# A change to a kernel

A Trainium2 kernel in Tile. Each change is traced through the code before it is run; then its result is given, and at the end why.

## The inputs

From the reference program:

~~~python
D_MODEL = 1024
BATCH = 1
SEQ = 256
DEPTH = 2
RET_HEADS = 4
RET_DK = 64
RET_DV = 128
RET_CHUNK = 128
ROPE_BASE = 10000.0
POOL_GROUPS = 4
POOL_DIM = 128
POOL_WINDOWS = (2, 4, 8, 16)
GDN_HEADS = 4
GDN_DK = 128
GDN_DV = 128
GDN_CONV = 4
GDN_CHUNK = 64
BRANCH_W = 512
N_BRANCH = 3
MOE_GROUPS = 4
MOE_EXPERTS_PER_GROUP = 4
MOE_TOP_K = 2
MOE_HIDDEN = 512
N_EXPERTS = MOE_GROUPS * MOE_EXPERTS_PER_GROUP
DEEPNORM_ALPHA = (2 * DEPTH) ** 0.25
DEEPNORM_BETA = (8 * DEPTH) ** -0.25
LN_EPS = 1e-5
RMS_EPS = 1e-6
IN_SIZES = (RET_HEADS * RET_DK, RET_HEADS * RET_DK, RET_HEADS * RET_DV, RET_HEADS * RET_DV,
            POOL_GROUPS * POOL_DIM,
            GDN_HEADS * GDN_DK, GDN_HEADS * GDN_DK, GDN_HEADS * GDN_DV, GDN_HEADS * GDN_DV,
            GDN_HEADS, GDN_HEADS,
            N_BRANCH * D_MODEL)
IN_COLS = sum(IN_SIZES)
kernel_name = "hybrid_retention_pool_gdn_hiermoe_deepnorm"
~~~

The reference program's inputs, by name, type and shape:

~~~text
x: float32 [1, 256, 1024]
w_in: float32 [2, 1024, 7176]
pool_w: float32 [2, 4, 128, 128]
pool_scale: float32 [2, 512]
conv_w: float32 [2, 4, 1536]
A_log: float32 [2, 4]
dt_bias: float32 [2, 4]
gdn_norm_w: float32 [2, 128]
w_branch: float32 [2, 3, 512, 1024]
w_out: float32 [2, 1024, 1024]
ln1_g: float32 [2, 1024]
ln1_b: float32 [2, 1024]
router_coarse_w: float32 [2, 1024, 4]
router_coarse_b: float32 [2, 4]
router_fine_w: float32 [2, 1024, 16]
router_fine_b: float32 [2, 16]
w_gate: float32 [2, 16, 1024, 512]
w_up: float32 [2, 16, 1024, 512]
w_down: float32 [2, 16, 512, 1024]
ln2_g: float32 [2, 1024]
ln2_b: float32 [2, 1024]
~~~

## The kernel

This version passes the check below. Parts that the changes do not touch are left out, as marked.

~~~python
import math
from contextlib import ExitStack
import numpy as np
import concourse.bass as bass
import concourse.tile as tile
from concourse import mybir
from concourse._compat import with_exitstack
F32 = mybir.dt.float32
F32R = mybir.dt.float32r
I32 = mybir.dt.int32
BF16 = mybir.dt.bfloat16
AF = mybir.ActivationFunctionType
ALU = mybir.AluOpType
AX = mybir.AxisListType
ET = mybir.EngineType
PSUM = bass.MemoryType.PSUM
P = 128
T = 256
D = 1024
DEPTH = 2
ALPHA = (2 * DEPTH) ** 0.25
LN_EPS = 1e-5
RMS_EPS = 1e-6
WINDOWS = (2, 4, 8, 16)
SLOTS = 32
NE = 16
BIG = 1e30
WIDE = P + SLOTS
COL = {"rqk": 0, "rv": 512, "rg": 1024, "pu": 1536, "gq": 2048, "gk": 2560, "gv": 3072, "gz": 3584,
       "ba": 4096, "gate": 4104}
GROUPS = (0, 2, 1, 3)
CONST = {}
CONST_W = 0
# ... lines 34 to 37 left out
FIRST_W = CONST["iota"][0]
# ... lines 39 to 48 left out
    def put(name, a):
        o, w = CONST[name]
        c[:, o:o + w] = np.asarray(a, np.float64).reshape(P, w)
# ... lines 52 to 86 left out
def trunk(ctx: ExitStack, tc: tile.TileContext, x, w_in, pool_w, pool_scale, conv_w, A_log, dt_bias, gdn_norm_w,
# ... lines 88 to 91 left out
    cpool = ctx.enter_context(tc.tile_pool(name="cpool", bufs=1))
    pool = ctx.enter_context(tc.tile_pool(name="pool", bufs=1))
    pa = ctx.enter_context(tc.tile_pool(name="pa", bufs=4, space=PSUM))
    pt = ctx.enter_context(tc.tile_pool(name="pt", bufs=3, space=PSUM))
    pg_ = ctx.enter_context(tc.tile_pool(name="pg", bufs=1, space=PSUM))
    uid = [0]
    def mk(shape, tag, dt=F32, bufs=1, pool_=None):
        uid[0] += 1
        return (pool_ or pool).tile(shape, dt, tag=tag, name=f"{tag}_{uid[0]}", bufs=bufs)
    def ps_a():
        return mk([P, 512], "a", bufs=4, pool_=pa)
    turn = [0]
    def ps_t():
        turn[0] += 1
        if turn[0] % 4 == 0:
            return mk([P, 512], "g", bufs=1, pool_=pg_)
        return mk([P, 512], "t", bufs=3, pool_=pt)
    def ps4():
        return ps_t().rearrange("p (h i) -> p h i", h=4)
    def ps2():
        return ps_t().rearrange("p (h i) -> p h i", h=2)
    def page(tag, dt=F32, bufs=1, n=1024):
        return mk([P, n], tag, dt, bufs)
    def h4(t):
        return t.rearrange("p (h i) -> p h i", h=4)
    def bh4(t):
        return t.rearrange("p (b h i) -> p b h i", b=2, h=4)
    def dump(name, ap):
        if name in dbg:
            nc.gpsimd.dma_start(dbg[name], ap)
    def small(tag, shape, dt=F32, bufs=1):
        return mk(shape, "s_" + tag, dt, bufs)
    xt = cpool.tile([P, 2, D], F32, name="xt")
    cst = cpool.tile([P, DENSE_0], F32, name="cst")
    R = [mk([P, 2048], f"R{i}") for i in range(5)]
# ... lines 127 to 137 left out
    def nxt(slots):
        slots.append(slots.pop(0))
        return slots[-1]
    def slots(dt):
        return [mk([P, 2048], n, dt) for n in ("X1", "X2", "W0", "W1")]
    def C(name):
        o, w = CONST[name]
        if o < DENSE_0:
            return cst[:, o:o + w]
        if o < DENSE_1:
            return Mb[8][:, o - DENSE_0:o - DENSE_0 + w]
        return Mb[9][:, o - DENSE_1:o - DENSE_1 + w]
    ident, lt, maskd, tri, ones = C("ident"), C("lt"), C("maskd"), C("tri"), C("ones")
# ... lines 151 to 158 left out
    chan = cpool.tile([P, 104], F32, name="chan")
    trib = cpool.tile([P, P], BF16, name="trib")
    onesb = cpool.tile([P, P], BF16, name="onesb")
    def load_prep():
        nc.sync.dma_start(cst[:, FIRST_W:], consts[:, FIRST_W:DENSE_0])
        prep = page("zs", bufs=2, n=512)
        nc.sync.dma_start(prep[0:96, 0:P], conv_w.rearrange("l i (c p) -> (l i c) p", p=P))
        nc.sync.dma_start(prep[96:104, 0:P], pool_scale.rearrange("l (g p) -> (l g) p", p=P))
        pch = ps_t()
        nc.vector.memset(onesb, 1.0)
        nc.tensor.transpose(pch[:, 0:104], prep[0:104, 0:P], ident[0:104, 0:104])
        nc.vector.tensor_copy(chan, pch[:, 0:104])
    ring = R[1:] + R[:1]
    def pieces(src, cond=None, slot=None):
        r = slot
        if r is None:
            r = ring.pop(0)
            ring.append(r)
        views, parts, at = [], [], 0
        for piece in r if type(r) is tuple else (r,):
            k = piece.shape[1] * src.shape[1] // 2048
            views.append(piece.rearrange("p (a b) -> p a b", a=k))
            parts.append(src[:, at:at + k, :])
            at += k
        def issue():
            for v, part in zip(views, parts):
                nc.sync.dma_start(v, part, **({} if cond is None else {"cond": cond}))
        return views, issue
    def unit(src):
        views, issue = pieces(src)
        issue()
        return views[0]
    def kp(ap2):
        return ap2.rearrange("(k p) c -> p k c", p=P)
    last_pow, last_eps = [None], [None]
    def rstd_of(src_var, n, eps, tag, tag_v=None):
        ve = small(tag_v or tag + "v", [P, n])
        last_eps[0] = nc.vector.tensor_scalar_add(ve, src_var, eps)
        r = small(tag, [P, n])
        last_pow[0] = nc.gpsimd.tensor_tensor(r, ve, C("mhalf")[:, 0:n], op=ALU.pow)
        return r
    def moments(b, halves):
        st = small("lnst", [P, 2, 6], bufs=2)
        mv = small("lnmv", [P, 2], bufs=2)
        for c in range(2):
            nc.vector.bn_stats(st[:, c, :], halves[c])
        nc.vector.bn_aggr(mv, st)
        return mv, rstd_of(mv[:, 1:2], 1, LN_EPS, *(("w1", "e2") if b else ("lnr", "lnrv")))
    def normalize(b, halves, mv, r, g_bc, b_bc, on_dve=(0, 1)):
# ... lines 208 to 217 left out
        for s, src in parts:
            nc.vector.scalar_tensor_tensor(xt[:, b, s], src, mv[:, 0:1], g_bc[:, s], op0=ALU.subtract, op1=ALU.mult)
        for s, src in parts:
            nc.vector.scalar_tensor_tensor(xt[:, b, s], xt[:, b, s], r, b_bc[:, s], op0=ALU.mult, op1=ALU.add)
    def bcast(t, src, n):
        nc.gpsimd.dma_start(t[:, 0:n], src.to_broadcast([P, n]))
        return t[:, 0:n]
    def transpose_rows(src, b, evac, after=None):
        s = src.rearrange("p (k c) -> p k c", k=8)
        for q in range(2):
            p = ps4()
            with tc.issue_after(after.ins) if after else ExitStack():
                for j in range(4):
                    done = nc.tensor.transpose(p[:, j, :], s[:, 4 * q + j, :], ident)
            after = done
            evac(p, slice(4 * q, 4 * q + 4), slice(b * P, (b + 1) * P))
        return done
    def split_evac(hi, lo):
        def f(p, ks, ts_):
            nc.scalar.copy(hi[:, ks, ts_], p)
            nc.vector.tensor_sub(lo[:, ks, ts_], p, hi[:, ks, ts_])
        return f
    def split_w(src, n=None):
        wh = nxt(whs)
        wl = nxt(wls)
        h, lo = (wh, wl) if n is None else (w.rearrange("p (k n) -> p k n", n=n) for w in (wh, wl))
        nc.scalar.copy(h, src)
        nc.vector.tensor_sub(lo, src, h)
        return wh, wl
    def mm3(acc, hi, lo, wh, wl, first, last):
        nc.tensor.matmul(acc, hi, wh, start=first, stop=False)
        nc.tensor.matmul(acc, lo, wh, start=False, stop=False)
        nc.tensor.matmul(acc, hi, wl, start=False, stop=last)
    def mh(t):
        return t[:, None, :].to_broadcast([P, 4, P])
    def flat(v):
        return v.rearrange("p a b -> p (a b)")
    tbs = [slice(0, P), slice(P, T)]
    for l in range(DEPTH):
# ... lines 257 to 260 left out
        done = None
        for b in range(2):
            done = transpose_rows(xt[:, b, :], b, split_evac(xh, xl), done)
        def proj(c0):
            acc = [ps_a(), ps_a()]
            for hf in range(2):
                u = lead.pop() if lead else unit(kp(w_in[l])[:, 4 * hf:4 * hf + 4, c0:c0 + 512])
                for q in range(2):
                    wh, wl = split_w(flat(u[:, 2 * q:2 * q + 2, :]))
                    for kk in range(2):
                        k = 4 * hf + 2 * q + kk
                        s = slice(kk * 512, kk * 512 + 512)
                        for b in range(2):
                            mm3(acc[b], xh[:, k, tbs[b]], xl[:, k, tbs[b]], wh[:, s], wl[:, s], k == 0, k == 7)
            return acc
        def gdn_conv(which, ci, cv):
            acc = proj(COL[which])
            tok = nxt(toks).rearrange("p (b c) -> p b c", b=2)
# ... lines 279 to 293 left out
                    def w(i):
                        c = l * 48 + i * 12 + ci * 4 + h
                        return chan[:, c:c + 1]
# ... lines 297 to 302 left out
        K = gdn_conv("gk", 1, h4(Mb[0][:, 0:1024]))
        Q = gdn_conv("gq", 0, h4(Mb[0][:, 1024:2048]))
        V = gdn_conv("gv", 2, h4(Mb[5][:, 0:1024]))
        def sm(tag, shape=None):
            return small(tag, shape or [P, 2, 4])
        wba = sm("wsm", [P, 8, 32])
# ... lines 309 to 328 left out
        def bc2(t):
            return t[:, None, :].to_broadcast([P, 2, 4])
# ... lines 331 to 350 left out
        for s, src in ((0, K), (1, Q)):
# ... lines 352 to 360 left out
        for hh in range(2):
# ... lines 362 to 374 left out
        U, E = bh4(Mb[1][:, 0:1024]), bh4(Mb[1][:, 1024:2048])
# ... lines 376 to 431 left out
        Ud, X, row, tmp = (page(t, bufs=2, n=512)[:, 0:P].rearrange("p (u i) -> p u i", u=8)
                           for t in ("t2", "t2", "zs", "zs"))
# ... lines 434 to 472 left out
        WT = bh4(Mb[0][:, 0:1024])
        UU = U
# ... lines 475 to 484 left out
        GO = bh4(Mb[5][:, 0:1024])
# ... lines 486 to 522 left out
        def new_y():
            return mk([P, 4, T], "yh", F32R), mk([P, 4, T], "yl", F32R)
        def lift(r, yh, yl):
# ... lines 526 to 550 left out
            return None if first else done
        def transpose_y(src, b, yh, yl):
            p = ps4()
            for h in range(4):
                nc.tensor.transpose(p[:, h, :], src[:, h, :], ident)
            nc.scalar.copy(yh[:, :, tbs[b]], p)
            nc.vector.tensor_sub(yl[:, :, tbs[b]], p, yh[:, :, tbs[b]])
        acc = proj(COL["rqk"])
        rtok = nxt(toks).rearrange("p (b c) -> p b c", b=2)
        for b in range(2):
            nc.scalar.copy(rtok[:, b, :], acc[b])
        acc = proj(COL["rv"])
        rv = bh4(Mb[7][:, 0:1024])
        for b in range(2):
            nc.scalar.copy(rv[:, b], h4(acc[b]))
        rot = Mb[6][:, 0:1024].rearrange("p (b c) -> p b c", b=2)
        qkT = Mb[6][:, 1024:2048].rearrange("p (j t) -> p j t", j=4)
        for b in range(2):
            src = rtok[:, b, :].rearrange("p (h s f) -> p h s f", h=8, s=2)
            dst = rot[:, b, :].rearrange("p (h s f) -> p h s f", h=8, s=2)
            xc = page("t2", bufs=2, n=512).rearrange("p (h s f) -> p h s f", h=8, s=2)
            xs = page("t2", bufs=2, n=512).rearrange("p (h s f) -> p h s f", h=8, s=2)
            nc.gpsimd.tensor_mul(xc, src, cosb[:, b, None, None, :].to_broadcast([P, 8, 2, 32]))
            (nc.vector if b else nc.gpsimd).tensor_mul(xs, src, sinb[:, b, None, None, :].to_broadcast([P, 8, 2, 32]))
            nc.vector.tensor_sub(dst[:, :, 0, :], xc[:, :, 0, :], xs[:, :, 1, :])
            nc.vector.tensor_add(dst[:, :, 1, :], xs[:, :, 0, :], xc[:, :, 1, :])
            p = ps4()
            for j in range(4):
                nc.tensor.transpose(p[:, j, :], rot[:, b, j * P:(j + 1) * P], ident)
            nc.scalar.copy(qkT[:, :, tbs[b]], p)
        nc.vector.tensor_scalar_mul(oss, oss, 1.0 / P)
        orr = rstd_of(oss.rearrange("p b h -> p (b h)"), 8, RMS_EPS, "orr")
# ... lines 583 to 585 left out
        sc1 = h4(page("t2", bufs=2, n=512))
        for hh in range(2):
            r = slice(64 * hh, 64 * hh + 64)
            p = ps2()
            p1 = ps_t()[:, 0:T].rearrange("p (h i) -> p h i", h=2)
            for hp in range(2):
                nc.tensor.matmul(p[:, hp, :], qkT[r, 2 + hp, 0:P], qkT[r, hp, :], start=True, stop=True)
                nc.tensor.matmul(p1[:, hp, :], qkT[r, 2 + hp, P:T], qkT[r, hp, P:T], start=True, stop=True)
            nc.vector.tensor_mul(sc0[:, hh::2, :], p, decay[:, hh::2, :])
            nc.vector.tensor_mul(sc1[:, hh::2, :], p1, decay[:, hh::2, 0:P])
        ro = bh4(Mb[6][:, 0:1024])
        rst, rmv = sm("rst", [P, 8, 6]), sm("rmv", [P, 8, 2])
        for b in range(2):
            p = ps4()
            for h in range(4):
                nc.tensor.matmul(p[:, h, :], sc0[:, h, tbs[b]], rv[:, 0, h, :], start=True, stop=b == 0)
                if b == 1:
                    nc.tensor.matmul(p[:, h, :], sc1[:, h, :], rv[:, 1, h, :], start=False, stop=True)
            nc.scalar.copy(ro[:, b], p)
            for h in range(4):
                nc.vector.bn_stats(rst[:, 4 * b + h, :], ro[:, b, h, :])
                nc.vector.bn_aggr(rmv[:, 4 * b + h, :], rst[:, 4 * b + h, :])
        rrs = rstd_of(rmv[:, :, 1], 8, LN_EPS, "rrs")
        acc = proj(COL["rg"])
        sg = bh4(Mb[6][:, 1024:2048])
        for b in range(2):
            nc.scalar.activation(sg[:, b], h4(acc[b]), AF.Silu)
        acc = proj(COL["pu"])
        pu = nxt(toks).rearrange("p (b c) -> p b c", b=2)
        for b in range(2):
            nc.scalar.copy(pu[:, b, :], acc[b])
        pw = h4(Mb[5][:, 1536:2048])
        nc.gpsimd.dma_start(pw, pool_w[l].rearrange("g c d -> c g d"))
        pT = sc0
        yh, yl = new_y()
        for q in range(2):
            p = ps2()
            for gg in range(2):
                gi = 2 * q + gg
                gs = slice(gi * P, (gi + 1) * P)
                nc.tensor.matmul(p[:, gg, 0:P], pu[:, 0, gs], band0[:, gi, 0:P], start=True, stop=True)
                nc.tensor.matmul(p[:, gg, P:T], pu[:, 0, gs], band0[:, gi, P:T], start=True, stop=False)
                nc.tensor.matmul(p[:, gg, P:T], pu[:, 1, gs], band1[:, gi, :], start=False, stop=True)
            nc.scalar.copy(pT[:, 2 * q:2 * q + 2, :], p)
            p = ps2()
            for gg in range(2):
# ... lines 632 to 639 left out
        for b in range(2):
            for h in range(4):
                nc.vector.tensor_scalar(ro[:, b, h, :], ro[:, b, h, :], rmv[:, 4 * b + h, 0:1],
                                        rrs[:, 4 * b + h:4 * b + h + 1], op0=ALU.subtract, op1=ALU.mult)
            nc.gpsimd.tensor_mul(ro[:, b], ro[:, b], sg[:, b])
        dump(f"ret{l}", ro)
        lift(1, yh, yl)
# ... lines 647 to 650 left out
        acc = proj(COL["gz"])
        nwb = bcast(sm("row", [P, P]), gdn_norm_w[l:l + 1, :], P)
        nwz = Dm
        for b in range(2):
            nc.scalar.activation(nwz[:, b], h4(acc[b]), AF.Silu)
            nc.gpsimd.tensor_mul(nwz[:, b], nwz[:, b], mh(nwb))
            for h in range(4):
                nc.vector.scalar_tensor_tensor(GO[:, b, h, :], GO[:, b, h, :], orr[:, b, h:h + 1], nwz[:, b, h, :],
# ... lines 659 to 665 left out
        mxh, mxl = xh, xl
        done = None
        for b in range(2):
            done = transpose_rows(mixed[b], b, split_evac(mxh, mxl), done)
        lng = bcast(nxt(toks), ln1_g[l:l + 1, :], D)
        lnb = bcast(nxt(toks), ln1_b[l:l + 1, :], D)
        acc = [[ps_a(), ps_a()], [ps_a(), ps_a()]]
        sides = [slice(0, 512), slice(512, 1024)]
        def mix(k, b, half, w):
            s = sides[half]
            mm3(acc[b][half], mxh[:, k, tbs[b]], mxl[:, k, tbs[b]], w[0][:, s], w[1][:, s], k == 0, k == 7)
        ws = []
        for u4 in range(4):
            u = unit(kp(w_out[l])[:, 2 * u4:2 * u4 + 2, :])
            if u4 == 2:
                whs.append(mk([P, 1024], "yh", F32R))
                wls += [mk([P, 1024], t, F32R) for t in ("yl", "mix1")]
            for kk in range(2):
                with tc.issue_after(lifted.ins):
                    ws.append(split_w(u[:, kk, :]))
            if u4 < 2:
                for k in (2 * u4, 2 * u4 + 1):
# ... lines 688 to 693 left out
        for half in range(2):
            for k in range(4, 8):
                mix(k, 1, half, ws[k])
        for b in range(2):
            for half in range(2):
                s = sides[half]
                nc.vector.scalar_tensor_tensor(xt[:, b, s], xt[:, b, s], ALPHA, acc[b][half], op0=ALU.mult, op1=ALU.add)
            halves = [xt[:, b, s] for s in sides]
            normalize(b, halves, *moments(b, halves), lng, lnb, (0, 1) if b else (0,))
        dump(f"x1_{l}", xt)
        acc = [[ps_a(), ps_a()], [ps_a(), ps_a()]]
        aid = small("row", [P, P])
        nc.gpsimd.tensor_scalar_mul(aid, ident, ALPHA)
        def start_acc(b, half, after=None):
            with tc.issue_after(after.ins) if after else ExitStack():
                nc.tensor.matmul(acc[b][half], aid, xt[:, b, half * 512:half * 512 + 512], start=True, stop=False)
        rbn, rb = small("rbn", [P, 20]), small("rb", [P, 20])
        nc.gpsimd.dma_start(rbn[:, 0:4], rc_b[l:l + 1, :].to_broadcast([P, 4]))
        nc.gpsimd.dma_start(rbn[:, 4:20], rf_b[l:l + 1, :].to_broadcast([P, 16]))
        for at, g in enumerate(GROUPS):
            nc.gpsimd.tensor_copy(rb[:, at:at + 1], rbn[:, g:g + 1])
            nc.gpsimd.tensor_copy(rb[:, 4 + 4 * at:8 + 4 * at], rbn[:, 4 + 4 * g:8 + 4 * g])
        X1, X2, W0, W1 = slots(F32)
        xT = X1.rearrange("p (k t) -> p k t", k=8)
        def ev32(p, ks, ts_):
            nc.scalar.copy(xT[:, ks, ts_], p)
        logits, part = mk([P, 512], "g", bufs=1, pool_=pg_), page("zs", bufs=2, n=512)
        plg = logits[:, T:T + 40].rearrange("p (b c) -> p b c", b=2)
        turned_b = None
        for b in range(2):
# ... lines 724 to 727 left out
            for i in range(2):
                for j in range(4):
                    k = 4 * i + j
                    scored = nc.tensor.matmul(logits[32 * j:32 * j + 32, tbs[b]], wr[:, k, :], xT[:, k, tbs[b]],
                                              start=i == 0, stop=i == 1, tile_position=(0, 32 * j))
            start_acc(0, 1, scored) if b else None
            nc.vector.tensor_copy(part[:, tbs[b]], logits[:, tbs[b]])
            routed = nc.tensor.matmul(plg[:, b, :], part[:, tbs[b]], selr, start=True, stop=True)
        lg = small("lg", [P, 2, 20])
        nc.vector.tensor_tensor(lg, plg, rb[:, None, :].to_broadcast([P, 2, 20]), op=ALU.add)
        start_acc(1, 0, routed)
        def b4(t):
            return t[:, :, None].to_broadcast([P, 2, 4])
        lg5 = lg.rearrange("p b (g e) -> p (b g) e", g=5)
        other = lg5[:, :, None, :].to_broadcast([P, 10, 4, 4])
        own = lg5[:, :, :, None].to_broadcast([P, 10, 4, 4])
        ge, gt = (page("ul", bufs=2, n=160).rearrange("p (b x) -> p b x", b=2) for _ in range(2))
        beat = small("beat", [P, 2, 5, 4])
        nc.vector.tensor_tensor(ge.rearrange("p b (g e o) -> p (b g) e o", g=5, e=4), other, own, op=ALU.is_ge)
        nc.vector.tensor_tensor(gt.rearrange("p b (g e o) -> p (b g) e o", g=5, e=4), other, own, op=ALU.is_gt)
        nc.vector.tensor_tensor(ge, ge, C("before")[:, None, :].to_broadcast([P, 2, 80]), op=ALU.mult)
        nc.vector.tensor_tensor(ge, ge, gt, op=ALU.max)
        nc.vector.tensor_reduce(beat.rearrange("p b g e -> p (b g e)"),
                                ge.rearrange("p b (x o) -> p (b x) o", o=4), axis=AX.X, op=ALU.add)
        ohg = small("ohg", [P, 2, 4])
        nc.vector.tensor_scalar(ohg, beat[:, :, 0, :], 0.0, None, op0=ALU.is_equal)
        fine = beat[:, :, 1:5, :]
        og = ohg[:, :, :, None].to_broadcast([P, 2, 4, 4])
        sel = small("sel", [P, 2, 4, 4], BF16)
        for b in range(2):
            nc.vector.scalar_tensor_tensor(sel[:, b].rearrange("p e g -> p g e"), fine[:, b], 1.5, og[:, b],
                                           op0=ALU.is_lt, op1=ALU.mult)
        sel = sel.rearrange("p b e g -> p (b e g)")
        pp = ps_t()[:, 0:48]
        nc.tensor.matmul(pp[:, 0:32], trib, sel, start=True, stop=False)
        nc.tensor.matmul(pp[:, 16:32], onesb, sel[:, 0:16], start=False, stop=True)
        nc.tensor.matmul(pp[:, 32:48], onesb, sel[:, 0:16], start=True, stop=False)
        counted = nc.tensor.matmul(pp[:, 32:48], onesb, sel[:, 16:32], start=False, stop=True)
        start_acc(1, 1, counted)
        pos = small("pos", [P, 2, 16])
        nc.vector.scalar_tensor_tensor(pos.rearrange("p b e -> p (b e)"), pp[:, 0:32], 1.0, sel, op0=ALU.add, op1=ALU.mult)
        base, own_pos = small("rrv", [P, 16]), small("rst", [P, 2, 16])
        nc.vector.tensor_scalar(base, pp[:, 32:48], float(SLOTS), float(P), op0=ALU.is_gt, op1=ALU.mult)
        nc.vector.tensor_tensor(own_pos, pos, base[:, None, :].to_broadcast([P, 2, 16]), op=ALU.subtract)
        G2 = page("t2", bufs=2, n=512).rearrange("p (i b e s) -> p i b e s", i=2, b=2, e=4)
        gT2 = mk([P, 2, T], "t2", F32R, 2)
        def quad_slots(q):
            G = G2[:, q % 2]
            if q == 0:
                for b in range(2):
                    nc.vector.tensor_tensor(G[:, b], own_pos[:, b, 0:4, None].to_broadcast([P, 4, SLOTS]),
                                            iota[:, None, 0:SLOTS].to_broadcast([P, 4, SLOTS]), op=ALU.is_equal)
            else:
                for b in range(2):
                    for e in range(4):
                        nc.gpsimd.tensor_scalar(G[:, b, e, :], iota[:, 0:SLOTS], own_pos[:, b, 4 * q + e:4 * q + e + 1], None,
                                                op0=ALU.is_equal)
            return [G[:, b].rearrange("p e s -> p (e s)") for b in range(2)]
        xks = [xt[:, b, :].rearrange("p (k c) -> p k c", k=8) for b in range(2)]
        xgs = [X1[:, 1024 * i:1024 * i + 1024].rearrange("p (k s) -> p k s", k=8) for i in range(2)]
        def gather(dst, picks, ks, turns, p, at=None):
            at = ks[0] if at is None else at
            width = dst.shape[2]
            view = p[:, 0:len(ks) * width].rearrange("p (k s) -> p k s", s=width)
            for i, k in enumerate(ks):
                for b in range(2):
                    done = nc.tensor.matmul(view[:, i, :], xks[b][:, k, :], picks[b], start=b == 0, stop=b == 1)
            if turns % 2:
                nc.vector.tensor_copy(dst[:, at:at + len(ks), :], view)
            else:
                nc.scalar.copy(dst[:, at:at + len(ks), :], view)
            return done
        Gq = quad_slots(0)
        cnt = small("cnt", [P, 16], I32)
        nc.vector.tensor_copy(cnt, pp[:, 32:48])
        for i in range(2):
            done = gather(xgs[0], Gq, [2 * i, 2 * i + 1], i, ps_t())
        plan, kind, top = small("rmv", [P, 16], I32), small("rr", [P, 16]), small("nmr", [P, 1])
        nc.vector.tensor_scalar(kind, pp[:, 32:48], 0.0, None, op0=ALU.is_gt)
        for at in (SLOTS, P):
            nc.vector.scalar_tensor_tensor(kind, pp[:, 32:48], float(at), kind, op0=ALU.is_gt, op1=ALU.add)
        nc.vector.tensor_copy(plan, kind)
        nc.vector.tensor_reduce(top, pp[:, 32:48], axis=AX.X, op=ALU.max)
        topi = small("topi", [P, 1], I32)
        nc.vector.tensor_copy(topi, top)
        scratch = page("zs", bufs=2, n=512)[:, 0:128]
        oh1, oh2, dif = (scratch[:, 32 * i:32 * i + 32].rearrange("p (b g e) -> p b g e", b=2, g=4)
                         for i in range(3))
        mx, ce, pg = small("mx", [P, 2]), small("ce", [P, 2, 4]), small("pg", [P, 2])
        e2, w1 = small("e2", [P, 2]), small("w1", [P, 2])
        for b in range(2):
            nc.vector.scalar_tensor_tensor(oh1[:, b], fine[:, b], 0.0, og[:, b], op0=ALU.is_equal, op1=ALU.mult)
            nc.vector.scalar_tensor_tensor(oh2[:, b], fine[:, b], 1.0, og[:, b], op0=ALU.is_equal, op1=ALU.mult)
        nc.vector.tensor_reduce(mx, lg[:, :, 0:4], axis=AX.X, op=ALU.max)
        nc.vector.tensor_sub(dif, oh2, oh1)
        nc.vector.tensor_sub(ce, lg[:, :, 0:4], b4(mx))
        nc.vector.tensor_mul(dif, dif, lg[:, :, 4:20].rearrange("p b (g e) -> p b g e", g=4))
        nc.scalar.activation(ce, ce, AF.Exp)
        nc.vector.tensor_reduce(e2, dif.rearrange("p b g e -> p b (g e)"), axis=AX.X, op=ALU.add)
        nc.vector.tensor_reduce(pg, ce, axis=AX.X, op=ALU.add)
        nc.scalar.activation(e2, e2, AF.Exp)
        ahead = small("brk", [P, 2])
        nc.scalar.activation(ahead, e2, AF.Silu)
        nc.vector.reciprocal(pg, pg)
        nc.vector.tensor_scalar_add(w1, e2, 1.0)
        nc.vector.reciprocal(w1, w1)
        nc.vector.tensor_mul(w1, w1, pg)
        nc.vector.tensor_mul(e2, e2, w1)
        comb = small("comb", [P, 2, 4, 4])
        for b in range(2):
            nc.vector.tensor_scalar_mul(oh1[:, b], oh1[:, b], w1[:, b:b + 1])
        for b in range(2):
            nc.vector.scalar_tensor_tensor(comb[:, b].rearrange("p e g -> p g e"), oh2[:, b], e2[:, b:b + 1], oh1[:, b],
                                           op0=ALU.mult, op1=ALU.add)
        comb = comb.rearrange("p b e g -> p b (e g)")
        dump(f"comb{l}", comb)
        dense_ring = list(ring)
        halves = (page("mix0"), mk([P, 1024], "W2"))
        ring[:] = [Mb[i] for i in (0, 1, 2, 3, 4, 8, 7, 9, 6, 5)] + ring + [halves, W0, W1, X2, T16]
        held = len(ring)
        units = []
        def weights(e, j):
            we_ = GROUPS[e % 4] * 4 + e // 4
            if j < 4:
                return kp((w_up if j % 2 else w_gate)[l, we_])[:, 4 * (j // 2):4 * (j // 2) + 4, :]
            return kp(w_down[l, we_])[:, 2 * (j - 4):2 * (j - 4) + 2, :]
        def expert_unit(i):
            e, j = divmod(i, 6)
            views, issue = pieces(weights(e, j), spv[e] > 0 if i >= held else None)
            units.append([v[:, k, :] for v in views for k in range(v.shape[1])])
            return issue
        def fetch(upto):
            while len(units) < min(upto, 6 * NE):
                expert_unit(len(units))()
        hh, hoT = (page("ul", bufs=2, n=512) for _ in range(2))
        y = page("yh")
        gg = small("wsm", [P, 2, P])
        with tc.issue_after(last_pow[0].ins):
            nc.gpsimd.memset(hh, 0.0)
            nc.gpsimd.memset(y, 0.0)
        turn[0] = 0
        gu_0, bank_t, bank_c, gu_1 = (ps_t() for _ in range(4))
        gus = [gu_1, gu_0]
        def weigh(h, r, src, w):
            nc.scalar.activation(h, src, AF.Identity, scale=w)
            nc.vector.scalar_tensor_tensor(r, src, w, h, op0=ALU.mult, op1=ALU.subtract)
        def picks(eng, e, start=0.0):
            for b in range(2):
                last = eng.tensor_scalar(gg[:, b, :], iota, start, pos[:, b, e:e + 1], op0=ALU.add, op1=ALU.is_equal)
            return last
        xo = [page("zs", bufs=2, n=512).rearrange("p (k s) -> p k s", k=4) for _ in range(2)]
        goT, wo = small("goT", [P, T], F32R), small("wo", [P, 1])
        def overflow(e, u, own, other):
            for i, p in enumerate((other, bank_c)):
                gather(xo[i], [gg[:, b, :] for b in range(2)], list(range(4 * i, 4 * i + 4)), i, p, 0)
            for j, p in enumerate((other, bank_c)):
                for k in range(8):
                    up = nc.tensor.matmul(p, xo[k // 4][:, k % 4, :], u[j + 2 * (k // 4)][k % 4], start=k == 0, stop=k == 7)
            nc.scalar.activation(hoT, other, AF.Silu)
            for s in (slice(0, T), slice(T, 2 * T)):
                nc.vector.tensor_mul(hoT[:, s], hoT[:, s], bank_c[:, s])
            with tc.issue_after(up.ins):
                for b in range(2):
                    nc.tensor.transpose(bank_t[:, tbs[b]], gg[:, b, :], ident)
                for b in range(2):
                    nc.tensor.matmul(bank_t[:, T:T + 1], gg[:, b, :], comb[:, b, e:e + 1], start=b == 0, stop=b == 1)
            nc.scalar.copy(goT, bank_t[:, 0:T])
            nc.vector.tensor_copy(wo, bank_t[:, T:T + 1])
            p = h4(other)
            for k in range(4):
                nc.tensor.transpose(p[:, k, :], hoT[:, k * P:(k + 1) * P], ident)
            nc.scalar.copy(h4(hoT)[:, 0:2], p[:, 0:2])
            nc.vector.tensor_copy(h4(hoT)[:, 2:4], p[:, 2:4])
            for half, p in enumerate((bank_c, own)):
                s = sides[half]
                for k in range(4):
                    nc.tensor.matmul(p, hoT[:, k * P:k * P + P], u[4 + k // 2][k % 2][:, s], start=k == 0, stop=k == 3)
                weigh(hi[:, s], lo[:, s], p, wo)
            for half, s in enumerate(sides):
                for yy in (hi, lo):
                    for b in range(2):
                        nc.tensor.matmul(acc[b][half], goT[:, tbs[b]], yy[:, s], start=False, stop=False)
        def gate_up(e):
            xg = xgs[e // 4 % 2]
            es = slice(e % 4 * SLOTS, (e % 4 + 1) * SLOTS)
            p = gus[e % 2]
            for k in range(8):
                for j in range(4):
                    c = (j % 2) * 256
                    nc.tensor.matmul(p[32 * j:32 * j + 32, 0:256], xg[:, k, es],
                                     units[6 * e + j // 2 + 2 * (k // 4)][k % 4][:, c:c + 256], start=k == 0, stop=k == 7,
                                     tile_position=(0, 32 * j))
            nc.scalar.activation(hh[64:128, 0:256], p[0:64, 0:256], AF.Silu)
            nc.vector.tensor_mul(hh[64:128, 256:512], hh[64:128, 0:256], p[64:128, 0:256])
        def turned(bank):
            p = bank[:, 0:128].rearrange("p (c s) -> p c s", c=2)
            for c in range(2):
                done = nc.tensor.transpose(p[:, c, :], hh[64:128, 256 + c * P:256 + (c + 1) * P], ident[64:128, 64:128])
            hT = small("hT", [P, 2, 2, SLOTS])
            nc.vector.tensor_copy(hT, p.rearrange("p c (f s) -> p f c s", f=2))
            return hT, done
        def down(e, hT, p=bank_t):
            ps = p if type(p) is list else [p] * 4
            for k in range(4):
                for j in range(4):
                    done = nc.tensor.matmul(ps[j][32 * j:32 * j + 32, 0:256], hT[:, k // 2, k % 2, :],
                                     units[6 * e + 4 + k // 2][k % 2][:, 256 * j:256 * j + 256], start=k == 0, stop=k == 3,
                                     tile_position=(0, 32 * j))
            if type(p) is list:
                return done
            ys = slice(32 * (e % 4), 32 * (e % 4) + 32)
            for j in range(4):
                dst, src = y[ys, 256 * j:256 * j + 256], p[32 * j:32 * j + 32, 0:256]
                nc.scalar.copy(dst, src)
            return done
        def slot_rows(G, q):
            p = bank_c
            for b in range(2):
                nc.tensor.transpose(p[:, tbs[b]], G[b], ident)
            for b in range(2):
                nc.tensor.matmul(p[:, T:T + 4], G[b], comb[:, b, 4 * q:4 * q + 4], start=b == 0, stop=b == 1)
            nc.scalar.copy(gT2[:, q % 2], p[:, 0:T])
            nc.vector.tensor_tensor(w4, p[:, T:T + 4], C("quad"), op=ALU.mult)
            nc.vector.tensor_reduce(wqs[q % 2], w4, axis=AX.X, op=ALU.add)
        def weighed(q):
            for half in range(2):
                s = slice(half * 512, half * 512 + 512)
                weigh(hi[:, s], lo[:, s], y[:, s], wqs[q % 2])
        def scatter(q):
            for half in range(2):
                s = slice(half * 512, half * 512 + 512)
                for yy in (hi, lo):
                    for b in range(2):
                        nc.tensor.matmul(acc[b][half], gT2[:, q % 2, tbs[b]], yy[:, s], start=False, stop=False)
        wqs, w4 = (small("mx", [P, 1]), small("pg", [P, 1])), small("ce", [P, 4])
        fetch(held)
        hi, lo = mk([P, D], "mix1", F32R), mk([P, D], "yl", F32R)
        Gs = {0: Gq, 1: quad_slots(1)}
        deciders = [ET.PE, ET.DVE, ET.Activation]
        def load(ap, engines=deciders):
            return nc.values_load_multi_w_load_instructions(
                ap, engines=engines, min_val=0, max_val=T,
                skip_runtime_bounds_check_because="a count of tokens, at most T")[1]
        def refetch(e):
            for j in range(6):
                pieces(weights(e, j), slot=ring[j])[1]()
        gather(xgs[0], Gq, [4, 5], 0, bank_t)
        done = gather(xgs[0], Gq, [6, 7], 1, bank_c)
        with tc.issue_after(done.ins):
            most = load(topi[0:1, :], deciders + [ET.SP])[0]
            with tc.If(most > WIDE):
                for e in range(NE):
                    with tc.If(load(cnt[0:1, e:e + 1], deciders + [ET.SP])[0] > WIDE):
                        refetch(e)
                        picks(nc.vector, e, float(WIDE))
                        overflow(e, units[0:6], *gus)
                refetch(0)
        spv = load(cnt[0:1, :], [ET.SP])
        picks(nc.gpsimd, 0)
        k, hT = load(plan[0:1, 0:1])[0], None
        for e in range(NE):
            q = e // 4
            own, other = gus[e % 2], gus[(e + 1) % 2]
            if e % 4 == 2:
                slot_rows(Gs[q], q)
            with tc.If((k & 1) > 0):
                gate_up(e)
            if q < 3:
                gather(xgs[(q + 1) % 2], Gs[q + 1], [2 * (e % 4), 2 * (e % 4) + 1], e, bank_c)
            with tc.If(k > 1):
                overflow(e, units[6 * e:6 * e + 6], own, other)
            if e + 1 < NE:
                picked = picks(nc.gpsimd, e + 1)
            if e % 4 == 1 and q:
                weighed(q - 1)
            downed = down(e - 1, hT) if e else done
            with tc.issue_after(downed.ins):
                hT, placed = turned(own)
            if e % 4 == 1 and q:
                scatter(q - 1)
            fetch(6 * e + 4 + held)
            if e + 1 < NE:
                with tc.issue_after(placed.ins):
                    k = load(plan[0:1, e + 1:e + 2])[0]
            if e % 4 == 3 and q < 2:
                with tc.issue_after(picked.ins):
                    Gs[q + 2] = quad_slots(q + 2)
        front, last = slice(0, 96), slice(96, 128)
        for s in sides:
            weigh(hi[front, s], lo[front, s], y[front, s], wqs[1][front])
        banks = gus + [bank_t, bank_c]
        downed = down(NE - 1, hT, banks)
        with tc.issue_after(downed.ins):
            for b in range(2):
                for half, s in enumerate(sides):
                    for yy in (hi, lo):
                        nc.tensor.matmul(acc[b][half], gT2[front, 1, tbs[b]], yy[front, s], start=False, stop=False)
        for j in range(4):
            s = slice(256 * j, 256 * j + 256)
            weigh(hi[last, s], lo[last, s], banks[j][32 * j:32 * j + 32, 0:256], wqs[1][last])
        for b in range(2):
            for half, s in enumerate(sides):
                for yy in (hi, lo):
                    nc.tensor.matmul(acc[b][half], gT2[last, 1, tbs[b]], yy[last, s], start=False, stop=yy is lo)
        gb = ring[0]
        ring[:] = [r for r in ring if any(r is x_ for x_ in R)]
        lng, lnb = gb[:, 0:1024], gb[:, 1024:2048]
        nc.sync.dma_start(lng, ln2_g[l:l + 1, :].to_broadcast([P, D]))
        nc.sync.dma_start(lnb, ln2_b[l:l + 1, :].to_broadcast([P, D]))
        stats = [moments(b, acc[b]) for b in range(2)]
        with tc.issue_after(last_eps[0].ins):
            for b in range(2):
                normalize(b, acc[b], *stats[b], lng, lnb, (0,) if b else (0, 1))
        dump(f"x2_{l}", xt)
    for b in range(2):
        for s in (slice(0, 512), slice(512, 1024)):
            (nc.scalar if b else nc.sync).dma_start(out[0, b * P:(b + 1) * P, s], xt[:, b, s])
_INS = ["x", "w_in", "pool_w", "pool_scale", "conv_w", "A_log", "dt_bias", "gdn_norm_w", "w_branch", "w_out",
        "ln1_g", "ln1_b", "router_coarse_w", "router_coarse_b", "router_fine_w", "router_fine_b",
        "w_gate", "w_up", "w_down", "ln2_g", "ln2_b"]
_OUTS = [((1, T, D), "float32")]
def kernel(**inputs):
    import concourse.bacc as _bacc
    from concourse.bass_utils import run_bass_kernel_spmd as _run
    nc = _bacc.Bacc("TRN2", target_bir_lowering=False, num_devices=1)
    arrays, args = {}, []
    inputs = dict(inputs, consts=make_consts())
    for name in _INS + ["consts"]:
        a = np.ascontiguousarray(inputs[name])
        arrays[f"in_{name}_dram"] = a
        args.append(nc.dram_tensor(f"in_{name}_dram", a.shape, mybir.dt.from_np(a.dtype), kind="ExternalInput").ap())
    for i, (shape, dtype) in enumerate(_OUTS):
        dt = mybir.dt.from_np(np.dtype(dtype))
        args.append(nc.dram_tensor(f"out_{i}_dram", shape, dt, kind="ExternalOutput").ap())
    with tile.TileContext(nc) as tc:
        trunk(tc, *args)
    r = _run(nc, [arrays], core_ids=[0])
    return r.results[0]["out_0_dram"]
~~~

## The check

Each version is built for the chip and then run in the instruction-level simulator with its race detector on. The run must end, and the outputs must be finite and agree with the reference within bounds. A version can fail by a data race, a semaphore race, a deadlock, NaN or inf, wrong values, a read of memory that it has not written, or a refusal by the build. The simulator fills memory that was never written with NaN and refuses most reads of bytes that still belong to an earlier tile. Tile gives a tile its slot at its first write; tiles of one tag take their slots in the order in which the code first writes them, while other ready work may be reordered; a deadlock over slots is found when the kernel is built.

## Change 1, to the kernel above

~~~diff
--- before.py
+++ after.py
@@ -845,20 +845,24 @@
         halves = (page("mix0"), mk([P, 1024], "W2"))
         ring[:] = [Mb[i] for i in (0, 1, 2, 3, 4, 8, 7, 9, 6, 5)] + ring + [halves, W0, W1, X2, T16]
         held = len(ring)
-        units = []
+        units, fetched = [[None] * 6 for _ in range(NE)], [0]
         def weights(e, j):
             we_ = GROUPS[e % 4] * 4 + e // 4
             if j < 4:
                 return kp((w_up if j % 2 else w_gate)[l, we_])[:, 4 * (j // 2):4 * (j // 2) + 4, :]
             return kp(w_down[l, we_])[:, 2 * (j - 4):2 * (j - 4) + 2, :]
-        def expert_unit(i):
-            e, j = divmod(i, 6)
-            views, issue = pieces(weights(e, j), spv[e] > 0 if i >= held else None)
-            units.append([v[:, k, :] for v in views for k in range(v.shape[1])])
-            return issue
+        def place(i):
+            pair, r = divmod(i, 12)
+            return (2 * pair + r // 4, r % 4) if r < 8 else (2 * pair + (r - 8) // 2, 4 + r % 2)
+        def rows_of(views):
+            return [v[:, k, :] for v in views for k in range(v.shape[1])]
         def fetch(upto):
-            while len(units) < min(upto, 6 * NE):
-                expert_unit(len(units))()
+            while fetched[0] < min(upto, 6 * NE):
+                e, j = place(fetched[0])
+                views, issue = pieces(weights(e, j), spv[e] > 0 if fetched[0] >= held else None)
+                units[e][j] = rows_of(views)
+                issue()
+                fetched[0] += 1
         hh, hoT = (page("ul", bufs=2, n=512) for _ in range(2))
         y = page("yh")
         gg = small("wsm", [P, 2, P])
@@ -907,39 +911,35 @@
                 for yy in (hi, lo):
                     for b in range(2):
                         nc.tensor.matmul(acc[b][half], goT[:, tbs[b]], yy[:, s], start=False, stop=False)
-        def gate_up(e):
-            xg = xgs[e // 4 % 2]
-            es = slice(e % 4 * SLOTS, (e % 4 + 1) * SLOTS)
-            p = gus[e % 2]
+        def gate_up(pair):
+            p = gus[pair % 2]
             for k in range(8):
                 for j in range(4):
-                    c = (j % 2) * 256
-                    nc.tensor.matmul(p[32 * j:32 * j + 32, 0:256], xg[:, k, es],
-                                     units[6 * e + j // 2 + 2 * (k // 4)][k % 4][:, c:c + 256], start=k == 0, stop=k == 7,
+                    e = 2 * pair + j % 2
+                    nc.tensor.matmul(p[32 * j:32 * j + 32, :], xgs[e // 4 % 2][:, k, e % 4 * SLOTS:(e % 4 + 1) * SLOTS],
+                                     units[e][j // 2 + 2 * (k // 4)][k % 4], start=k == 0, stop=k == 7,
                                      tile_position=(0, 32 * j))
-            nc.scalar.activation(hh[64:128, 0:256], p[0:64, 0:256], AF.Silu)
-            nc.vector.tensor_mul(hh[64:128, 256:512], hh[64:128, 0:256], p[64:128, 0:256])
-        def turned(bank):
-            p = bank[:, 0:128].rearrange("p (c s) -> p c s", c=2)
-            for c in range(2):
-                done = nc.tensor.transpose(p[:, c, :], hh[64:128, 256 + c * P:256 + (c + 1) * P], ident[64:128, 64:128])
-            hT = small("hT", [P, 2, 2, SLOTS])
-            nc.vector.tensor_copy(hT, p.rearrange("p c (f s) -> p f c s", f=2))
+            nc.scalar.activation(hh[64:128, :], p[0:64, :], AF.Silu)
+            nc.vector.tensor_mul(hh[64:128, :], hh[64:128, :], p[64:128, :])
+        def turned(pair):
+            p = gus[pair % 2][:, 0:256].rearrange("p (k s) -> p k s", k=4)
+            for k in range(4):
+                done = nc.tensor.transpose(p[:, k, :], hh[64:128, k * P:(k + 1) * P], ident[64:128, 64:128])
+            hT = xo[0][:, :, 0:64]
+            nc.vector.tensor_copy(hT, p)
             return hT, done
-        def down(e, hT, p=bank_t):
-            ps = p if type(p) is list else [p] * 4
+        def down(pair, hT):
             for k in range(4):
                 for j in range(4):
-                    done = nc.tensor.matmul(ps[j][32 * j:32 * j + 32, 0:256], hT[:, k // 2, k % 2, :],
-                                     units[6 * e + 4 + k // 2][k % 2][:, 256 * j:256 * j + 256], start=k == 0, stop=k == 3,
-                                     tile_position=(0, 32 * j))
-            if type(p) is list:
-                return done
-            ys = slice(32 * (e % 4), 32 * (e % 4) + 32)
+                    e = 2 * pair + j // 2
+                    done = nc.tensor.matmul(bank_t[32 * j:32 * j + 32, :], hT[:, k, 32 * (j // 2):32 * (j // 2) + 32],
+                                            units[e][4 + k // 2][k % 2][:, sides[j % 2]], start=k == 0, stop=k == 3,
+                                            tile_position=(0, 32 * j))
+            return done
+        def store(pair):
             for j in range(4):
-                dst, src = y[ys, 256 * j:256 * j + 256], p[32 * j:32 * j + 32, 0:256]
-                nc.scalar.copy(dst, src)
-            return done
+                at = 64 * (pair % 2) + 32 * (j // 2)
+                nc.scalar.copy(y[at:at + 32, sides[j % 2]], bank_t[32 * j:32 * j + 32, :])
         def slot_rows(G, q):
             p = bank_c
             for b in range(2):
@@ -968,9 +968,13 @@
             return nc.values_load_multi_w_load_instructions(
                 ap, engines=engines, min_val=0, max_val=T,
                 skip_runtime_bounds_check_because="a count of tokens, at most T")[1]
-        def refetch(e):
-            for j in range(6):
-                pieces(weights(e, j), slot=ring[j])[1]()
+        def refetch(which):
+            u = []
+            for i, (e, j) in enumerate(which):
+                views, issue = pieces(weights(e, j), slot=ring[i])
+                issue()
+                u.append(rows_of(views))
+            return u
         gather(xgs[0], Gq, [4, 5], 0, bank_t)
         done = gather(xgs[0], Gq, [6, 7], 1, bank_c)
         with tc.issue_after(done.ins):
@@ -978,53 +982,64 @@
             with tc.If(most > WIDE):
                 for e in range(NE):
                     with tc.If(load(cnt[0:1, e:e + 1], deciders + [ET.SP])[0] > WIDE):
-                        refetch(e)
+                        u = refetch([(e, j) for j in range(6)])
                         picks(nc.vector, e, float(WIDE))
-                        overflow(e, units[0:6], *gus)
-                refetch(0)
+                        overflow(e, u, *gus)
+                refetch([place(i) for i in range(6)])
         spv = load(cnt[0:1, :], [ET.SP])
         picks(nc.gpsimd, 0)
-        k, hT = load(plan[0:1, 0:1])[0], None
-        for e in range(NE):
-            q = e // 4
-            own, other = gus[e % 2], gus[(e + 1) % 2]
-            if e % 4 == 2:
-                slot_rows(Gs[q], q)
-            with tc.If((k & 1) > 0):
-                gate_up(e)
+        kinds = load(plan[0:1, 0:2])
+        for pair in range(NE // 2):
+            q, second = divmod(pair, 2)
+            own, other = gus[pair % 2], gus[(pair + 1) % 2]
+            last_pair = pair == NE // 2 - 1
+            some = (kinds[0] | kinds[1]) & 1
+            with tc.If(some > 0):
+                gate_up(pair)
             if q < 3:
-                gather(xgs[(q + 1) % 2], Gs[q + 1], [2 * (e % 4), 2 * (e % 4) + 1], e, bank_c)
-            with tc.If(k > 1):
-                overflow(e, units[6 * e:6 * e + 6], own, other)
-            if e + 1 < NE:
-                picked = picks(nc.gpsimd, e + 1)
-            if e % 4 == 1 and q:
+                for i in range(2):
+                    done = gather(xgs[(q + 1) % 2], Gs[q + 1], [4 * second + 2 * i, 4 * second + 2 * i + 1], i,
+                                  bank_c[:, 256 * i:256 * i + 256])
+            for i in range(2):
+                e = 2 * pair + i
+                with tc.If(kinds[i] > 1):
+                    overflow(e, units[e], own, other)
+                if e + 1 < NE:
+                    picked = picks(nc.gpsimd, e + 1)
+            fetch(12 * pair + 8 + held)
+            if q and not second:
                 weighed(q - 1)
-            downed = down(e - 1, hT) if e else done
-            with tc.issue_after(downed.ins):
-                hT, placed = turned(own)
-            if e % 4 == 1 and q:
-                scatter(q - 1)
-            fetch(6 * e + 4 + held)
-            if e + 1 < NE:
-                with tc.issue_after(placed.ins):
-                    k = load(plan[0:1, e + 1:e + 2])[0]
-            if e % 4 == 3 and q < 2:
+            with tc.issue_after(done.ins):
+                hT, done = turned(pair)
+            with tc.issue_after(done.ins):
+                if second:
+                    slot_rows(Gs[q], q)
+                elif q:
+                    scatter(q - 1)
+            if last_pair:
+                break
+            with tc.If(some > 0):
+                down(pair, hT)
+                store(pair)
+            fetch(12 * pair + 12 + held)
+            with tc.issue_after(done.ins):
+                kinds = load(plan[0:1, 2 * pair + 2:2 * pair + 4])
+            if second and q < 2:
                 with tc.issue_after(picked.ins):
                     Gs[q + 2] = quad_slots(q + 2)
-        front, last = slice(0, 96), slice(96, 128)
+        front, last = slice(0, 64), slice(64, 128)
+        downed = down(NE // 2 - 1, hT)
         for s in sides:
             weigh(hi[front, s], lo[front, s], y[front, s], wqs[1][front])
-        banks = gus + [bank_t, bank_c]
-        downed = down(NE - 1, hT, banks)
         with tc.issue_after(downed.ins):
             for b in range(2):
                 for half, s in enumerate(sides):
                     for yy in (hi, lo):
                         nc.tensor.matmul(acc[b][half], gT2[front, 1, tbs[b]], yy[front, s], start=False, stop=False)
-        for j in range(4):
-            s = slice(256 * j, 256 * j + 256)
-            weigh(hi[last, s], lo[last, s], banks[j][32 * j:32 * j + 32, 0:256], wqs[1][last])
+        for half, s in enumerate(sides):
+            for i in range(2):
+                r, at = slice(64 + 32 * i, 96 + 32 * i), 64 * i + 32 * half
+                weigh(hi[r, s], lo[r, s], bank_t[at:at + 32, :], wqs[1][r])
         for b in range(2):
             for half, s in enumerate(sides):
                 for yy in (hi, lo):
~~~

### Trace

1. The diff, hunk by hunk.
- `units` becomes a 16×6 table. `place` orders fetches by pair (8 gate/up units, then 4 down units). `fetch` counts in `fetched`. This touches the ring slots and `spv`.
- `gate_up`, `turned` and `down` take a pair, use 512 columns, and use banks `gus[pair % 2]` and `bank_t`. `hT` aliases `xo[0]` (tag `zs`). `store` writes `y`.
- `refetch` takes an (e, j) list and returns views.
- The loop runs 8 pairs, with `kinds`, `some`, two gathers in halves of `bank_c`, and `down`/`store` under `If`.
- The tail splits `front`/`last` at 64 instead of 96 and reads `bank_t`.

2. Ring lifetimes. From the printed lines, `held` = 10 + 5 + 5 = 20.
- `place(0..3)` = (0,0..3), `place(4..7)` = (1,0..3), `place(8..11)` = (0,4),(0,5),(1,4),(1,5).
- Pair 0 needs indices 0–11, all inside `fetch(held)`. `fetch(28)` reuses the slots of 0–7, written in the code after `gate_up` and both overflows. `fetch(32)` reuses 8–11, after `down`.
- Pair 3 needs 36–47, and 56 are already fetched. `fetch(64)` replaces 36–43 and `fetch(68)` replaces 44–47.
- Pair 5 ends with `fetch(92)`. In pair 6, `fetch(100)` caps at 96 and replaces 72–75. Pair 7 needs 84–95, which stay intact.
No unit is overwritten before its last reader.

3. `refetch`. After 20 pops the ring is back at its start, so `ring[0..5]` hold indices 0–5. The wide path views slots 4 and 5 as [2,1024] through the returned `u`. `refetch([place(i) for i in range(6)])` restores (0,0..3),(1,0),(1,1), which is exactly what `units` points at.

4. Does an empty expert beside a busy one read unwritten weights? Its DMA is skipped by `spv[e] > 0`, but each slot was filled unconditionally for an index below 20, so finite earlier weights remain. Its `xg` columns are gathered from all-zero picks, giving silu(0)·0 = 0. For kind 2, `own_pos = pos - 128` matches no slot, with the same zero result.

5. Index mapping.
- `gate_up`: j=0 is e0 gate, j=1 is e1 gate, j=2 is e0 up, j=3 is e1 up. The unit index `j // 2 + 2 * (k // 4)` is 0 or 2 for gate and 1 or 3 for up.
- Silu of `p[0:64]` goes to `hh[64:128]` and is multiplied by `p[64:128]`, so e0 sits at partitions 64–95 and e1 at 96–127. The multiply has one PSUM input and one SBUF input.
- The transposes give [128,64] per k. `p` is [P,4,64] and matches `xo[0][:, :, 0:64]`.
- `down`: j=1 is e0 side 1, j=2 is e1 side 0. Each output is 512 fp32, one bank, in its own quadrant with its own `start`.
- `store` for pair 3, j=3: `at` = 64 + 32 = 96 = 32·(7 % 4).
- Tail, i=1, half=0: `r` = 96:128, `at` = 64, which is j=2, expert 15 side 0.
All of these agree.

6. The `hT` alias. `nc.vector.tensor_copy(hT, p)` is unconditional and writes every byte that `down` reads. The next `overflow` gather into `xo[0]` comes in the following pair, after `down`. No overflow follows pair 7's `turned`.

7. Skipped `down`/`store`. `y` keeps the memset zero or the previous quad's finite rows, and `wqs` and `gT2` are zero for empty slots. The contribution is zero.

8. Quad order.
- `weighed(q - 1)` runs in pair 2q ahead of that pair's `store` into `y[0:64]`. `scatter(q - 1)` follows with no overflow between them, so `hi`/`lo` survive.
- `slot_rows(q)` runs in pair 2q+1 before `quad_slots(q + 2)` rewrites `G2[:, q % 2]`.
- `Gs[2]` exists from the end of pair 1 and is first read in pair 2.
- `xgs[(q + 1) % 2]` is filled with k 0–3 in pair 2q and k 4–7 in pair 2q+1. Its last earlier reader is pair 2q−1.

9. Halves of `bank_c`. Each view is 2·128 = 256 columns. Each accumulation group finishes (b=0, b=1) before the next `start`. ScalarE evacuating half 0 and TensorE writing half 1 are two engines in one tile, which Tile serialises by bank.

10. Conditions. `some` and `kinds[i]` are loaded on PE, DVE and Activation, which are the engines in `gate_up`, `down` and `store`. Whether the builder accepts `|` on loaded values is not printed. `T16`, `Mb` and `iota` are also defined in lines left out.

11. Tail matmuls. Two sets accumulate into the same four banks `acc[b][half]`, over all 128 output partitions:
- `gT2[front, 1, tbs[b]], yy[front, s]` with operands on partitions 0–63;
- `gT2[last, 1, tbs[b]], yy[last, s]` with operands on partitions 64–127.
The Trainium skill, "TensorE: Matmul & The Clock Gate", says the row tile follows the operands' start partition. These are therefore row tiles 0 and 64, both 64 rows high. Before the change the heights were 96 and 32. The Trainium skill, "PSUM — Partial Sum Buffer", says two TensorE writes from different row tiles of one tiling mode must not meet in one bank and quadrant, and that software has to synchronise them.

12. What orders the two sets?
- The `last` matmuls wait for `weigh(hi[r, s], lo[r, s], bank_t[at:at + 32, :], ...)`.
- Those weighs wait for `down` and for earlier readers of partitions 64–127.
- The `front` matmuls read partitions 0–63 only and write `acc`, which no ScalarE or VectorE instruction touches until `moments`.
- Tile gives two TensorE instructions queue order only, and `issue_after(downed.ins)` adds no semaphore.
So no wait chain runs from a `front` matmul's completion to the `last` matmul on the same bank.

13. Does queue order close it? In code order, six matmuls lie between the two sets on any one bank: `acc[0][0]` is written at positions 1–2 and again at 9–10. The TensorE page gives matmul starts and ends in program order, but also lets one matmul's drain overlap the next and lets different row tiles run concurrently. It does not state that an earlier matmul has ended before a later one on another row tile starts. The spacing makes an overlap in time unlikely, but no line enforces it. The suspicion stays open.

14. Other row-tile writes. The four `turned` transposes share row tile 64. The earlier PE writes to `own` are read by ScalarE or VectorE first, so a semaphore chain lies between them.

15. Weighing. Steps 2–9 and 14 close on printed lines: values, lifetimes and shapes are consistent, and space shrinks by tag `hT`. One hazard remains, the tail's two 64-row tiles accumulating into each `acc` bank with no semaphore between them, met at the end of layer 0. It is unsynchronised on every schedule, though physically spaced, so a pass is nearly as likely. A build refusal over `|` ranks far below. The forecast is a PSUM bank conflict between the `front` and `last` matmuls.

Verdict before the run: it fails with a data race (chance of passing: 44 in 100).

### Result

The version failed with a data race.

~~~text
PsumBankConflict: PSUM bank conflict (core 0): PE WRITE(a_212_2131) and the earlier PE WRITE(a_212_2131) both use PSUM bank 0, partitions 0-31, and nothing orders them: the earlier instruction is PE instruction #2012 and engine PE is only synchronized with PE instructions through #2010. PSUM collision: two Tensor Engine matmuls from different row tiles (stationary operands at SBUF partitions 0 and 64, tiling mode 64x128) write the same PSUM bank quadrant (partitions 0-127 and 0-127) without ordering. The PE array runs different row tiles of one tiling mode concurrently; on trn2 this is NRT error 1004 (PSUM_COLLISION) at 4 or more fp32 columns per matmul and silently wrong sums at 1-2 columns.
Prior Instruction I-5833 :  PE Matmult wait:S[DVE_49]>=679 out=[dt.float32@a_212_2131_set:[[512, 128], [1, 512]]] in=[dt.float32r@yl_274_2328_set:[[1024, 64], [1, 512]], dt.float32r@t2_240_2230_set+256:[[512, 64], [1, 128]]] start_tensor_calc=False stop_tensor_calc=False tile_size=(64, 128) tile_position=(0, 0) 
Current Instruction I-5848 :  PE Matmult wait:S[Activation_49]>=459 out=[dt.float32@a_212_2131_set:[[512, 128], [1, 512]]] in=[dt.float32r@mix1_273_2327_set+65536:[[1024, 64], [1, 512]], dt.float32r@t2_240_2230_set+33024:[[512, 64], [1, 128]]] start_tensor_calc=False stop_tensor_calc=False tile_size=(64, 128) tile_position=(64, 0) 
~~~

## Trying a fix

Step 11 found this fault, and step 12 found no wait. The message's stationary operands at SBUF partitions 0 and 64 are the `gT2[front, ...]` and `gT2[last, ...]` slices, with `yl` (I-5833) and `mix1` (I-5848) streaming into one `acc` bank. The repair must give that bank one row tile.

~~~diff
--- before.py
+++ after.py
@@ -1028,13 +1028,8 @@
                 with tc.issue_after(picked.ins):
                     Gs[q + 2] = quad_slots(q + 2)
-        front, last = slice(0, 64), slice(64, 128)
-        downed = down(NE // 2 - 1, hT)
+        front = slice(0, 64)
+        down(NE // 2 - 1, hT)
         for s in sides:
             weigh(hi[front, s], lo[front, s], y[front, s], wqs[1][front])
-        with tc.issue_after(downed.ins):
-            for b in range(2):
-                for half, s in enumerate(sides):
-                    for yy in (hi, lo):
-                        nc.tensor.matmul(acc[b][half], gT2[front, 1, tbs[b]], yy[front, s], start=False, stop=False)
         for half, s in enumerate(sides):
             for i in range(2):
@@ -1044,5 +1039,5 @@
             for half, s in enumerate(sides):
                 for yy in (hi, lo):
-                    nc.tensor.matmul(acc[b][half], gT2[last, 1, tbs[b]], yy[last, s], start=False, stop=yy is lo)
+                    nc.tensor.matmul(acc[b][half], gT2[:, 1, tbs[b]], yy[:, s], start=False, stop=yy is lo)
         gb = ring[0]
         ring[:] = [r for r in ring if any(r is x_ for x_ in R)]
~~~

Each tail matmul now reads all 128 partitions, as `scatter` does, so no second row tile reaches an `acc` bank. The two half sums become one sum. The weighs fill rows 0-63 from `y` and rows 64-127 from `bank_t`, and each matmul waits for both. `stop` stays on the last `lo` write. No tile is added. The remaining risk is a fault later in the run, which the first one hid, in layer 1 or in the values. Chance of passing: 88 in 100.

The patched version passed the check.

The pass confirms that one full-height set removes the conflict, and that the run completes with values in bounds; the patched version was not run on a chip. This cures the fault: row tile 64 is gone from these `acc` writes. It gives up the early `front` matmuls, which could run while rows 64-127 were still being weighed. One row tile per bank was not the only possible repair, as the try's word "must" suggests: a wait on a semaphore from the completion of the `front` matmuls to the `last` matmuls would also order the two sets. Pairing stays, and the printed code shows no second place to mend.

## Why change 1 failed

The rule that decides is the one in the message and in the Trainium skill, "PSUM — Partial Sum Buffer": different row tiles of one tiling mode need synchronization on one bank and quadrant. Before the change the split at 96 gave operands of 96 and 32 rows; the unequal heights likely avoided a shared tiling mode.

Chip harm is unclear. That page ties error 1004 to overlapping writes and also says that matmuls complete in program order, and six matmuls separate the pair in code order.

The trace in hindsight. Steps 11 and 12 decided it, and they hold. The message's operands are positions 2 and 9 of step 13. The result settles that step's doubt for the check: queue order and spacing are not accepted as ordering, so step 15's "a pass is nearly as likely" overrated the spacing. Step 10's doubt about `|` is settled, since the version built and ran, as the patched version did. Step 4 rested on the left-out `iota` values. Because of `iota`, step 15 was too broad in saying that steps 2–9 close on printed lines.

To carry over. When a change makes matmuls from different row tiles of one tiling mode write one PSUM bank and quadrant, for example by moving a partition split, look for a semaphore chain from the completion of the first matmul to the second, or give both the same row tile. TensorE queue order alone does not order different row tiles of one tiling mode.
